# A change to a kernel

A Trainium2 kernel in raw Bass. Each change is traced through the code before it is run; then its result is given, and at the end why.

## The inputs

From the reference program:

~~~python
D_MODEL = 1024
BATCH = 1
SEQ = 512
DEPTH = 2
GRID_W = 64
CTX_LEN = 256
N_BRANCH = 4
BRANCH_W = D_MODEL // 2
GDN_HEADS = 4
GDN_DK = BRANCH_W // GDN_HEADS
GDN_DV = BRANCH_W // GDN_HEADS
GDN_CONV = 4
GDN_CHUNK = 64
HY_W = BRANCH_W
HY_ORDER = 2
HY_CONV = 3
HY_EMB = 33
HY_BANDS = (HY_EMB - 1) // 2
HY_FH = 64
HY_DECAY_TARGET = 1e-2
HY_FAST_PCT = 0.3
HY_SLOW_PCT = 1.5
HY_MIN_DECAY = math.log(HY_DECAY_TARGET) / HY_SLOW_PCT
HY_MAX_DECAY = math.log(HY_DECAY_TARGET) / HY_FAST_PCT
GQA_HEADS = 4
GQA_KV = 2
GQA_HD = BRANCH_W // GQA_HEADS
DIFF_HEADS = 4
DIFF_HD = BRANCH_W // DIFF_HEADS
DIFF_QK = DIFF_HD // 2
Q_BLOCK = 128
ROPE_THETA = 10000.0
EPS = 1e-6
ALPHA = (2.0 * DEPTH) ** 0.25
BETA = (8.0 * DEPTH) ** -0.25
N_IN = (3 * GDN_HEADS * GDN_DK + 4 * GDN_HEADS + BRANCH_W + 4 * HY_W + 2 * GQA_HEADS * GQA_HD + 2 * GQA_KV * GQA_HD
        + 4 * DIFF_HEADS * DIFF_QK + DIFF_HEADS * DIFF_HD + BRANCH_W + N_BRANCH * D_MODEL)
F32 = jnp.float32
~~~

The reference program's inputs, by name, type and shape:

~~~text
x: float32 [1, 512, 1024]
c: float32 [1, 1024]
ctx: float32 [1, 256, 1024]
c_ctx: float32 [1024]
w_ada: float32 [2, 1024, 3072]
b_ada: float32 [2, 3072]
w_in: float32 [2, 1024, 11792]
gdn_conv: float32 [2, 4, 1536]
gdn_a_log: float32 [2, 2, 4]
gdn_dt_bias: float32 [2, 2, 4]
gdn_norm: float32 [2, 128]
hy_conv: float32 [2, 3, 1536]
hy_w1: float32 [2, 33, 64]
hy_b1: float32 [2, 64]
hy_w2: float32 [2, 64, 64]
hy_b2: float32 [2, 64]
hy_w3: float32 [2, 64, 64]
hy_b3: float32 [2, 64]
hy_w4: float32 [2, 64, 2048]
hy_freq: float32 [2, 64]
hy_bias: float32 [2, 2, 512]
gqa_qn: float32 [2, 128]
gqa_kn: float32 [2, 128]
diff_lam: float32 [2, 4, 64]
diff_norm: float32 [2, 128]
w_br: float32 [2, 4, 512, 1024]
w_out: float32 [2, 1024, 1024]
ln_g: float32 [2, 1024]
ln_b: float32 [2, 1024]
~~~

## The kernel

This version passes the check below. Parts that the changes do not touch are left out, as marked.

~~~python
import math
from contextlib import ExitStack
import numpy as np
import concourse.bass as bass
from concourse import mybir
D = 1024
LAT, CTX = 512, 256
TOK = LAT + CTX
DEPTH = 2
BW = D // 2
HEADS, HD = 4, 128
KV = 2
# ... lines 13 to 16 left out
ALPHA = (2.0 * DEPTH) ** 0.25
P = 128
KT = D // P
LT, CT = LAT // P, CTX // P
NT = LT + CT
BT = BW // P
# ... lines 23 to 28 stand in the diff
PAR_GC, PAR_HC, PAR_QN, PAR_KN, PAR_GN, PAR_DN, PAR_AL, PAR_DT, PAR_LAM, PAR_B, PAR_FR, NPAR = (
    0, 48, 84, 85, 86, 87, 88, 96, 104, 360, 363, 364)
C_ID, C_LE, C_GT, C_GE, C_LT, C_ONE, C_SWAP, C_EPS = range(8)
# ... lines 32 to 34 left out
ALU, ACT, AX = mybir.AluOpType, mybir.ActivationFunctionType, mybir.AxisListType
# ... lines 36 to 49 left out
def opening(l):
    if l == 0:
        yield "net", 0, 0
        for q in range(4):
            yield "ada", 0, q
        yield "net", 1, 0
# ... lines 56 to 59 left out
        yield "net", 2, 0
# ... lines 61 to 139 left out
    yield "put", 0, 0
# ... lines 141 to 145 left out
    yield "put", 0, 1
# ... lines 147 to 156 left out
    yield "put", 1, 0
    yield "blk", 1, 1
    yield "u", 5, 0
    yield "u", 6, 0
    yield "u", 7, 0
# ... lines 162 to 176 stand in the diff
                if h and 1 <= at < (4 if l == 0 else 3):
                    yield "nrm", at - 1, 0
# ... lines 179 to 191 stand in the diff
    s = []
    for kind, a, b in opening(l):
        if kind == "ada":
# ... lines 195 to 197 left out
    for n, b in enumerate(BRANCHES):
        gates = [("w", O_MG + D * n + P * d) for d in range(8)]
        if b == "gdn":
            s += [("w", O_GDN + P * j) for j in range(12)] + gates[:7]
        if b == "hyena":
            first = [O_HY + 1024, O_HY, O_HY + 512]
            s += [("w", first[0])]
            for o in range(2):
                s += [("w", first[o] + P * j) for j in range(1, 4)] + [gates.pop(0)]
                for kind, st, m in convolution(l):
                    if kind == "gate":
                        s += [gates.pop(0)]
                    elif kind == "next":
                        s += [("w", first[o + 1])]
                    else:
                        s += [(kind, st, m)]
            s += [("w", first[2] + P * j) for j in range(1, 4)] + gates[:1]
# ... lines 215 to 227 left out
RAW_DUE = [16 * sum(RAW_DMAS[s % RAW:s + 1:RAW]) for s in range(len(STREAM))]
INV_AT = [i for i, x in enumerate(STREAM) if x[1] == "inv"]
LAYER_AT = [sum(x[0] < l for x in STREAM) for l in range(DEPTH)]
class Lane:
    def __init__(self, eng, sems):
        self.eng, self.sems = eng, sems
        self.made, self.due, self.pieces, self.owner = {}, {}, 0, {}
    def done(self, ins, name):
        ins.then_inc(self.sems[name], 1)
        self.made[name] = self.made.get(name, 0) + 1
    def own(self, name):
        self.eng.wait_ge(self.sems[name], self.made[name])
    def step(self, ins, name):
        self.done(ins, name)
        self.own(name)
    def take(self, name, n=1):
        self.due[name] = self.due.get(name, 0) + n
        self.eng.wait_ge(self.sems[name], self.due[name])
# ... lines 246 to 254 left out
def trunk(nc, A, out):
    es = ExitStack()
    with es:
        def sb(name, shape, dt=f32, stack=es):
            return stack.enter_context(nc.sbuf_tensor("t_" + name, shape, dt))
        names = ("stream_used", "w_hi", "w_ready", "fence_pe", "fence_act", "fence_dve", "act_step", "dve_step",
                 "ada_silu", "ada_row", "ada_t", "ada_mod",
                 "f_mlp", "f_arg", "f_sin", "f_h4", "f_sd", "f_w4", "f_fo", "f_oc", "f_stage",
                 "ln_var", "ln_sd", "ln_n", "ln_x", "ln_t", "ln_u", "ln_split",
# ... lines 264 to 269 left out
                 "on_ss", "on_sd", "on_x", "on_t", "on_ok",
                 "mg_sil", "mg_y", "mg_sg", "mg_br", "mg_acc", "gl_mm", "gl_ev",
                 "hy_z1", "hy_tr", "hy_z", "hy_fo", "hy_oc", "hy_ps", "hy_h", "hy_y", "hy_inv",
# ... lines 273 to 279 stand in the diff
        raw_ld = [es.enter_context(nc.semaphore(f"raw_ld{i}")) for i in range(RAW)]
        ht_ld = [es.enter_context(nc.semaphore(f"ht_ld{i}")) for i in range(3)]
        hs_ld = [es.enter_context(nc.semaphore(f"hs_ld{i}")) for i in range(2)]
# ... lines 283 to 285 left out
        logits = nc.dram_tensor("gate_logits", (DEPTH, 4, KT, P, TOK), f32, kind="Internal").ap()
        ps = es.enter_context(nc.psum_tensor("ps", [P, 8, 512], f32))
# ... lines 288 to 292 left out
        with ExitStack() as m:
            early = sb("early", [P, KT * TOK], stack=m)
        u_hi = sb("u_hi", [P, KT, TOK], f32r)
        with ExitStack() as m:
            u_lo = sb("u_lo", [P, KT, TOK], f32r, m)
        net = sb("net", [P, KT * TOK])
        acc = sb("acc", [P, KT * TOK])
        acc_f = acc[:, :].rearrange("p (k t) -> p k t", k=KT)
        acc_t = acc[:, :].rearrange("p (i d) -> p i d", i=NT)
# ... lines 302 to 309 left out
        grow = sb("grow", [2, D])
        sel = sb("sel", [2, 2, P])
        cs = sb("cs", [P, KT, 2])
        oT = sb("oT", [P, BT, TOK])
# ... lines 314 to 320 left out
        fz = net[0:33, 0:TOK]
        farg = net[0:64, TOK:2 * TOK]
        fk = net[0:64, 2 * TOK:3 * TOK]
        fmid = net[0:64, 3 * TOK:4 * TOK]
        mlpw = net[0:64, 4 * TOK:4 * TOK + 192]
        oT_flat = oT[:, :, :].rearrange("p a b -> p (a b)")
        fact = net[0:64, 4 * TOK + 192:5 * TOK + 192]
        w4 = net[0:64, 5 * TOK + 192:5 * TOK + 192 + 2048]
        abT = oT_flat[0:16, 2048:2048 + TOK]
        m_buf = oT_flat[:, 0:2 * BW].rearrange("p (d w) -> p d w", d=2)
        g_gst = oT_flat[:, 2 * BW:4 * BW].rearrange("p (d w) -> p d w", d=2)
# ... lines 332 to 341 stand in the diff
        row0 = early[0:1, 4096:4096 + BW]
        w4d = early[0:64, 4608:5632].rearrange("p (o w) -> p o w", o=2)
        uf = oT_flat[:, 0:2 * TOK].rearrange("p (a t) -> p a t", a=2)
        with ExitStack() as m:
            qT, kT = sb("g_qT", [P, HEADS, TOK], stack=m), sb("g_kT", [P, HEADS, TOK], stack=m)
            gtok = sb("gtok", [P, NT, BW], stack=m)
            state = sb("state", [P, 2, BW], stack=m)
# ... lines 349 to 353 left out
            with ExitStack() as m2:
# ... lines 355 to 357 left out
                wab = sb("wab", [P, KT * 16], stack=m2)
                wab_hi, wab_lo = sb("wab_hi", [P, KT * 16], f32r, m2), sb("wab_lo", [P, KT * 16], f32r, m2)
            with ExitStack() as m2:
                grp = sb("grp", [P, 2, 7, BW], stack=m2)
        ktok = acc[:, 0:NT * BW].rearrange("p (i w) -> p i w", i=NT)
        vtok = acc[:, NT * BW:2 * NT * BW].rearrange("p (i w) -> p i w", i=NT)
        with ExitStack() as m:
            z = sb("z", [P, NT, BW], stack=m)
            y = sb("y", [P, 2, 4 * BW], stack=m)
            hring = sb("hring", [P, 2, 2, 2, BW], stack=m)
            hcv_all = sb("hcv", [P, 4 * BW], stack=m)
            h_odd = sb("h_odd", [P, 2, BW], stack=m)
            h_gst = sb("h_gst", [P, 2, BW], stack=m)
# ... lines 371 to 373 left out
        with ExitStack() as m:
            aq = sb("aq", [P, HEADS, TOK], stack=m)
            ak = sb("ak", [P, HEADS, TOK], stack=m)
            av = sb("av", [P, NT, BW], stack=m)
            atok = sb("atok", [P, NT, BW], stack=m)
# ... lines 379 to 386 left out
            a_gst = sb("a_gst", [P, 2, BW], stack=m)
        with ExitStack() as m:
            b_hi, b_lo = sb("b_hi", [P, BT, TOK], f32r, m), sb("b_lo", [P, BT, TOK], f32r, m)
            sil = sb("sil", [P, 2, TOK], stack=m)
# ... lines 391 to 402 stand in the diff
        def tiles(full):
            return NT if full else LT
        def streams(l):
            return ((0, 0, LT), (1, LT, CT))[:2 - l]
# ... lines 407 to 416 left out
        def filter_inputs(l):
            yield w4, A["hy_w4"][l]
            for t0, nt in ((0, LT), (LT, CT)):
# ... lines 420 to 424 left out
        def residual(l, i):
            src = A["h1"] if l else A["x"] if i < LT else A["ctx"]
            r0 = P * (i if l or i < LT else i - LT)
# ... lines 428 to 433 stand in the diff
        FENCES = 10
        HS_DONE = (6, 10)
        def groups(l):
# ... lines 437 to 452 left out
        def items(l):
            return [(h, q) for h in range(HEADS) for q in range(tiles(l == 0))]
        def keys(q):
            return (0, TOK) if q < LT else (LAT, TOK)
# ... lines 457 to 461 left out
        def gate_units(l):
            return KT * len(segs(l == 0))
        WOVEN, LAST_TILES = KT - 1, 2
# ... lines 465 to 477 left out
        def _(sp):
            at, spectra = [0], [0]
            def load(dst, src, name):
                sp.dma_start(dst, src).then_inc(sems[name], 16)
            def pieces(n):
                for _ in range(n):
                    s = at[0]
                    if s >= RAW:
                        if IS_RAW[s - RAW]:
                            sp.wait_ge(sems["stream_used"], s - RAW + 1)
                        else:
                            sp.wait_ge(sems["w_ready"], CONV_OF[s - RAW] + 1)
                    x, dst = source(STREAM[s]), raw[:, s % RAW, :]
                    if STREAM[s][1] == "fwd":
                        nt = CT if STREAM[s][2] else LT
                        x = x.rearrange("p (c t f) -> p c t f", c=2, t=nt)
                        y = dst[:, 0:2 * nt * P].rearrange("p (r c h f) -> p r c h f", r=2, c=2, h=nt // 2)
                        for half in range(2):
                            for r in range(2):
                                sp.dma_start(y[64 * half:64 * half + 64, r, :, :, :], x[r:P:2, :, half:nt:2, :])\
                                    .then_inc(raw_ld[s % RAW], 16)
                    elif STREAM[s][1] == "inv" and STREAM[s][2]:
                        sp.dma_start(dst[:, 0:2 * CTX], x).then_inc(raw_ld[s % RAW], 16)
                    else:
                        sp.dma_start(dst, x).then_inc(raw_ld[s % RAW], 16)
                    at[0] += 1
            def fenced(n):
                for w in ("pe", "act", "dve"):
                    sp.wait_ge(sems["fence_" + w], n)
            def spectrum(l, st, o, m):
                i = spectra[0]
                if i >= 2:
                    sp.wait_ge(sems["hy_h"], i - 1)
                for a in range(2):
                    sp.dma_start(hring[:, i % 2, :, a, :], A["hs"][l, st, o, 2 * m + a]).then_inc(hs_ld[i % 2], 16)
                spectra[0] += 1
            def skip_tile(l, i):
                n = (NT if l else 0) + i
                if i >= 3:
                    sp.wait_ge(sems["wo_h"], n - 2)
                sp.dma_start(htile[:, n % 3, :], residual(l, i)).then_inc(ht_ld[n % 3], 16)
# ... lines 519 to 525 stand in the diff
                for a, b in segs(l == 0):
                    u = stored[0]
                    sp.wait_ge(sems["gl_ev"], u + 1)
                    stage = (g_gst, h_gst, a_gst, a_gst)[n]
                    sp.dma_start(logits[l, n, j, :, a:b], stage[:, u % 2, 0:b - a]).then_inc(gl_st[u % 2], 16)
                    stored[0] += 1
            def gate_loads(l, n):
                for i in range(2):
                    sp.wait_ge(gl_st[i], 16 * ((stored[0] + 1 - i) // 2))
                w = TOK if l == 0 else LAT
                for d in range(KT):
                    if d < WOVEN:
                        sp.dma_start(sg[:, d, 0:w], logits[l, n, d, :, 0:w]).then_inc(sg_ld[d // 4], 16)
# ... lines 539 to 544 left out
            def open_loads(l):
                for kind, a, b in opening(l):
                    if kind == "ada" and (a, b) in ((0, 3), (1, 0), (2, 0), (3, 0), (4, 0), (5, 0)):
                        if a >= 2:
                            sp.wait_ge(sems["ada_row"], 6 * l + a - 1)
                        elif a == 0 and l:
                            sp.wait_ge(sems["wo_t"], 2 * NT)
                        sp.dma_start(bada[:, a % 2, :], A["b_ada"][l][:, a * 512:(a + 1) * 512]).then_inc(bada_ld[a % 2], 16)
# ... lines 553 to 555 left out
            for l in range(DEPTH):
# ... lines 557 to 570 left out
                for i in range(2):
                    sp.wait_ge(hs_st[i], 16 * HS_DONE[l])
# ... lines 573 to 613 left out
                load(lng[:, :, :], A["ln"][l], "ld_ln")
                if l:
                    sp.wait_ge(sems["st_h"], 16 * NT)
# ... lines 617 to 620 left out
                for i in range(3, tiles(l == 0)):
# ... lines 622 to 624 left out
            sp.wait_ge(sems["st_h"], 16 * (NT + LT))
        @block.gpsimd
        def _(pool):
            for c, s in enumerate(CONV_AT):
                pool.wait_ge(sems["w_hi"], c + 1)
                pool.tensor_tensor(wlo[:, c % CONV, :], raw[:, s % RAW, :], whi[:, c % CONV, :].bitcast(f32),
# ... lines 631 to 637 stand in the diff
        @block.tensor
        def _(pe):
            ln = Lane(pe, sems)
            at, nslot, spectra, freed, owner = [0], [0], [0], {}, {}
            def claim(*banks):
                for b in banks:
                    if b in owner:
                        name, n = owner.pop(b)
                        pe.wait_ge(sems[name], n)
            def lend(name, *banks):
                freed[name] = freed.get(name, 0) + 1
                for b in banks:
                    owner[b] = (name, freed[name])
            def piece():
                s = at[0]
                at[0] += 1
# ... lines 654 to 659 left out
            def mm3(o, lh, ll, rh, rl, first, last):
                pe.matmul(o, lh, rh, start=first, stop=False)
                pe.matmul(o, lh, rl, start=False, stop=False)
                return pe.matmul(o, ll, rh, start=False, stop=last)
            def heads(bank, lhs, rhs):
                for h in range(HEADS):
                    c = slice(h * P, (h + 1) * P)
                    last = pe.matmul(ps[:, bank, c], lhs(h, c), rhs(h, c), start=True, stop=True)
                return last
            def turn(bank, src):
                for h in range(HEADS):
                    last = pe.transpose(ps[:, bank, h * P:(h + 1) * P], src[:, h * P:(h + 1) * P], ident)
                return last
            def project(full, reader, first=False):
                i = nslot[0] % 2
                nslot[0] += 1
                claim(2 * i, 2 * i + 1)
                hi, lo = piece()
                for k in range(KT):
                    if first:
                        ln.take("ln_split")
                    for a, b in segs(full):
                        last = mm3(slot(i)[:, a:b], hi[:, k * P:(k + 1) * P], lo[:, k * P:(k + 1) * P],
                                   u_hi[:, k, a:b], u_lo[:, k, a:b], k == 0, k == KT - 1)
                ln.done(last, "stream_used")
                lend(reader, 2 * i, 2 * i + 1)
            def gate_steps(l, banks):
                x = 0
                for j in range(WOVEN):
                    hi, lo = piece()
                    for a, b in segs(l == 0):
                        bank = banks[x % len(banks)]
# ... lines 692 to 851 left out
            def gdn_scan(l):
# ... lines 853 to 880 left out
                def within_chunk(d):
                    ln.take("g_at_ok")
                    claim(6)
                    ln.done(heads(6, lambda h, c: grp[:, d, 6, c], lambda h, c: grp[:, d, 0, c]), "g_oa")
                    lend("g_o2", 6)
# ... lines 886 to 889 left out
                for t in range(NT):
                    cc = [chunk(t, d) for d in range(2)]
                    outs = [l == 0 or c < LT for c in cc]
                    for lv in range(1, LEVELS):
# ... lines 894 to 937 left out
                        if lv == 2:
                            for d in range(2):
                                if outs[d]:
                                    ln.take("g_a")
                                    claim(3 * d)
# ... lines 943 to 947 left out
                    for d in range(2):
# ... lines 949 to 951 left out
                        claim(B + 2)
# ... lines 953 to 955 left out
                    for d in range(2):
                        B, tok = 3 * d, slice(cc[d] * P, (cc[d] + 1) * P)
                        if outs[d]:
                            claim(B)
# ... lines 960 to 963 left out
                    for d in range(2):
                        ln.take("g_vn_ok")
                        if t + 1 < NT:
                            ln.take("g_ktail")
                            claim(3 * d + 2)
                            ln.done(heads(3 * d + 2, lambda h, c: ktail[:, d, c], lambda h, c: grp[:, d, 0, c]), "g_su")
                            lend("g_s", 3 * d + 2)
                    for d in range(2):
                        if outs[d] and (d == 0 or t + 1 == NT):
                            within_chunk(d)
                    yield
            def out_norm(l, tok):
# ... lines 976 to 984 stand in the diff
                ln.take("mg_y", BT)
                for p in range(4):
                    hi, lo = piece()
                    for dd in range(2):
                        i = 2 + dd
                        claim(2 * i, 2 * i + 1)
                        for k in range(BT):
                            for a, b in segs(full):
                                c0 = (dd * BT + k) * P
                                last = mm3(slot(i)[:, a:b], hi[:, c0:c0 + P], lo[:, c0:c0 + P],
                                           b_hi[:, k, a:b], b_lo[:, k, a:b], k == 0, k == BT - 1)
                        ln.done(last, "stream_used" if dd else "mg_br")
                        lend("mg_acc", 2 * i, 2 * i + 1)
            def hyena(l):
                full = l == 0
                def to_tok(o, j, conv):
# ... lines 1001 to 1004 left out
                    spread(lambda t: parity_block(hcv[:, j % 2, :], 0, LT, t) if t < LT else
                           parity_block(hcv[:, j % 2, :], LAT, CT, t - LT), tiles(full), 2, "hy_tr", "hy_z")
                gates = gate_steps(l, hyena_banks(l))
                project(full, "cv_done")
                for o in range(2):
                    for j in range(1, 4):
                        project(full, "cv_done")
# ... lines 1012 to 1016 left out
                    for kind, st, m in convolution(l):
                        t0, nt = (LT, CT) if st else (0, LT)
# ... lines 1019 to 1021 left out
                        elif kind == "next":
                            project(full, "cv_done")
# ... lines 1024 to 1057 left out
            def attend(l, diff):
# ... lines 1059 to 1092 left out
                def scores(n):
                    h, q = its[n]
                    ka, kb = keys(q)
                    for c in range(nh):
                        i = (n * nh + c) % 2
                        claim(2 * i, 2 * i + 1)
                        r = slice(64 * c, 64 * c + 64) if diff else slice(0, P)
# ... lines 1100 to 1105 left out
                def turn_probs(n):
                    nk = (keys(its[n][1])[1] - keys(its[n][1])[0]) // P
                    ln.take("at_norm")
                    claim(4, 5)
                    for t in range(nk):
                        last = pe.transpose(slot(2)[:, t * P:(t + 1) * P],
                                            prob[:, n * nh % (2 * nh), t * P:(t + 1) * P], ident)
                    ln.done(last, "at_pt")
                    lend("at_pt_ok", 4, 5)
                def weigh(n):
# ... lines 1116 to 1119 left out
                    claim(b)
# ... lines 1121 to 1130 left out
                def main():
# ... lines 1132 to 1135 left out
                    scores(0)
                    yield
                    for n in range(len(its)):
# ... lines 1139 to 1160 stand in the diff
                        h, n = a // 2, a % 2
                        if a == 0:
                            ln.take("wo_in", 2)
                        hi, lo = piece()
                        for x, i in enumerate(halves(l)[h]):
                            bank = out_bank(l, h, n, x)
                            if b == 0:
# ... lines 1168 to 1174 stand in the diff
                    if kind == "evac":
                        for x in range(len(halves(l)[a])):
                            lend("wo_t", out_bank(l, a, b, x))
            for l in range(DEPTH):
                open_layer(l)
                fence(ln, "pe")
                steps = gate_steps(l, scan_banks(l))
# ... lines 1182 to 1191 stand in the diff
                merge(l)
                fence(ln, "pe")
                attend(l, False)
                fence(ln, "pe")
# ... lines 1196 to 1205 stand in the diff
        def _(act):
            ln = Lane(act, sems)
            nslot, stage, high, units, odd, used = [0], [0], [0], [0], [0], [0]
            def split_next():
# ... lines 1210 to 1213 left out
                act.activation(whi[:, c % CONV, :], raw[:, s % RAW, :], ACT.Copy).then_inc(sems["w_hi"], 1)
# ... lines 1215 to 1228 left out
            def gate_evacs(l, banks, stage):
                x = 0
                for j in range(WOVEN):
                    for a, b in segs(l == 0):
                        bank, u = banks[x % len(banks)], units[0]
# ... lines 1234 to 1242 left out
                        ln.done(run(stage[:, u % 2, 0:b - a], ps[:, bank, 0:b - a], ACT.Copy), "gl_ev")
# ... lines 1244 to 1271 left out
            def run(o, i, f, **kw):
                return act.activation(o, i, f, **kw)
# ... lines 1274 to 1286 left out
            def open_layer(l):
                if l == 0:
# ... lines 1289 to 1291 left out
                    act.dma_start(sel[:, :, :], A["sel"]).then_inc(sems["ld_const"], 16)
# ... lines 1293 to 1295 left out
                for kind, a, b in opening(l):
                    if kind == "net":
                        sine(l, a)
                        if a == 1:
                            for i in range(NT):
                                act.dma_start(acc_t[:, i, :], residual(l, i)).then_inc(sems["ld_h"], 16)
# ... lines 1302 to 1314 left out
                    if kind == "put":
# ... lines 1316 to 1318 left out
                        for i in range(2):
                            act.dma_start(A["hs"][l, st, o, 2 * b + i],
                                          hstage[:, n % 2, i, :].rearrange("p (a b) -> p a b", a=2)).then_inc(hs_st[n % 2], 16)
# ... lines 1322 to 1326 left out
                    if kind == "stat":
                        if l:
                            ln.take("wo_out")
                            act.dma_start(A["h1"][P * a:P * a + P, :], acc_t[:, a, :]).then_inc(sems["st_h"], 16)
# ... lines 1331 to 1466 left out
            def merge(l, n):
                w = width(l == 0)
                for j in range(BT):
                    pieces_used()
                    s = next_slot()
                    if j >= 2:
                        act.wait_ge(sems["mg_y"], ln.due.get("mg_y", 0) + j - 1)
                    ln.done(run(sil[:, j % 2, 0:w], s[:, 0:w], ACT.Silu), "mg_sil")
                ln.due["mg_y"] = ln.due.get("mg_y", 0) + BT
                for d in range(WOVEN):
                    act.wait_ge(sg_ld[d // 4], (16 * (WOVEN - 4) if d // 4 else 64) * (4 * l + n + 1))
                    ln.done(run(sg[:, d, 0:w], sg[:, d, 0:w], ACT.Sigmoid), "mg_sg")
                pieces_used()
                ln.done(run(sg[:, WOVEN, 0:w], next_slot()[:, 0:w], ACT.Sigmoid), "mg_sg")
                pieces_used(4)
# ... lines 1482 to 1492 left out
            def hyena(l):
# ... lines 1494 to 1500 left out
                for o in range(2):
# ... lines 1502 to 1508 left out
                    for kind, st, m in convolution(l):
# ... lines 1510 to 1522 left out
                        else:
                            pieces_used(1, False)
                            if m == frequencies(st) - 1:
                                for j in range(4):
                                    o0 = inverse_at(st, j)
                                    ins = run(oT[:, j, t0 * P:(t0 + nt) * P].rearrange("p (s r) -> p r s", r=2),
# ... lines 1529 to 1536 left out
            def attend(l, diff):
# ... lines 1538 to 1593 left out
                def put(n):
                    nk = keys(its[n][1])[1] - keys(its[n][1])[0]
                    ln.take("at_pt")
                    if n >= 2:
                        act.wait_ge(sems["at_pv"], pv0 + n - 1)
                    ln.done(run(pT[:, n % 2, 0:nk], slot(2)[:, 0:nk], ACT.Copy), "at_pt_ok")
                pt0, pv0 = ln.due.get("at_pt", 0), ln.due.get("at_pv", 0)
                def main():
# ... lines 1602 to 1605 left out
                    exps(0)
                    yield
                    for n in range(len(its)):
# ... lines 1609 to 1616 stand in the diff
                ln.due["at_pv"] = pv0 + len(its)
# ... lines 1618 to 1633 stand in the diff
            for l in range(DEPTH):
                open_layer(l)
                fence(ln, "act")
# ... lines 1637 to 1642 left out
                merge(l, 0)
# ... lines 1644 to 1646 left out
                merge(l, 1)
# ... lines 1648 to 1650 left out
                merge(l, 2)
# ... lines 1652 to 1655 left out
                merge(l, 3)
# ... lines 1657 to 1659 left out
        def _(dve):
# ... lines 1661 to 1667 left out
            def tt(o, a, b, op):
                return dve.tensor_tensor(o, a, b, op)
# ... lines 1670 to 1673 left out
            def stt(o, a, s, b, op0, op1):
                return dve.scalar_tensor_tensor(out=o, in0=a, scalar=s, in1=b, op0=op0, op1=op1)
            def step(ins):
                ln.step(ins, "dve_step")
            def split(x, hi, lo, name):
                step(dve.tensor_copy(hi, x))
                ln.done(tt(lo, x, hi.bitcast(f32), ALU.subtract), name)
            def layer_stats(x, st, m, name):
                for a in range(2):
                    last = dve.bn_stats(st[:, a, :], x[:, a * 512:(a + 1) * 512])
                step(last)
                ln.done(dve.bn_aggr(m, st[:, :, :]), name)
            def reduced(l, at_slot):
# ... lines 1687 to 1690 left out
                step(ts(a, slot(at_slot)[0:64, 0:w], par[0:64, PAR_B + i:PAR_B + i + 1], par[0:64, PAR_FR:PAR_FR + 1],
                        ALU.add, ALU.mult))
                step(ts(k, a, 1.0 / (2 * math.pi), MAGIC, ALU.mult, ALU.add))
                step(ts(k, k, MAGIC, None, ALU.subtract))
                for c in TWO_PI_PARTS:
                    step(stt(a, k, -c, a, ALU.mult, ALU.add))
                ln.done(ts(a, a, 3.1415925, -3.1415925, ALU.min, ALU.max), "f_arg")
            def row(l, n):
                dve.wait_ge(bada_ld[n % 2], 16 * (3 * l + n // 2 + 1))
                dst = mrow[:, n % 2, :] if n < 4 else grow[:, (n - 4) * 512:(n - 3) * 512]
                ln.done(tt(dst, ps[0:2, 6 + n % 2, :], bada[:, n % 2, :], ALU.add), "ada_row")
            def modulation(n):
# ... lines 1703 to 1706 left out
                else:
                    ln.done(ts(mod[:, 4 * n:4 * n + 4, :], t, 1.0, None, ALU.add), "ada_mod")
# ... lines 1709 to 1711 left out
                ln.done(ts(nmr[:, n, i:i + 1], v[:, i, 0:1], r[:, i:i + 1], -1.0, ALU.mult, ALU.mult), "ln_n")
            def summed(l, i):
                n = (NT if l else 0) + i
# ... lines 1715 to 1720 stand in the diff
                ln.done(tt(x, x, lng[:, 0, :], ALU.mult), "wo_g")
            def sum_weights(l):
# ... lines 1723 to 1725 left out
                step(tt(w[:, :, 0, :], w[:, :, 0, :], w[:, :, 1, :], ALU.add))
                ln.done(dve.tensor_copy(w[:, :, 1, :], w4d), "f_w4")
            def open_layer(l):
                g = groups(l)
                dve.wait_ge(sems["ld_par"], 16 * (l + 1))
                def taps(x, t):
# ... lines 1732 to 1734 left out
                    ln.done(tt(y, ps[:, b0:b0 + 2, :], dec[:, t0 + t, :].unsqueeze(1).broadcast_to([P, 2, BW]), ALU.mult),
                            "f_sd")
                    if t == 0:
                        ln.own("f_sd")
                        step(tt(row0, y[0:1, 0, :], y[0:1, 1, :], ALU.add))
                        step(stt(y[0:1, 0, :], row0, 0.5, hyb[:, o * BW:(o + 1) * BW], ALU.mult, ALU.add))
                        step(ts(y[0:1, 1, :], row0, 0.5, None, ALU.mult))
                for kind, a, b in opening(l):
                    if kind == "net":
# ... lines 1744 to 1784 left out
            def conv(s, cv, full, taps, c0, signal):
                ln.take("cv_tap")
                todo = [(a, b, x) for x in range(taps) if x != 1 for a, b in segs(full)]
                for n, (a, b, x) in enumerate(todo):
                    w = par[:, c0 + x:c0 + x + 1]
                    if x == 0:
                        ins = stt(cv[:, a + 1:b], s[:, a:b - 1], w, cv[:, a + 1:b], ALU.mult, ALU.add)
                    else:
                        ins = stt(cv[:, a:b - x + 1], s[:, a + x - 1:b], w, cv[:, a:b - x + 1], ALU.mult, ALU.add)
# ... lines 1794 to 1869 left out
            def gdn_scan(l):
# ... lines 1871 to 1907 left out
                def within_chunk(t, d):
                    c = chunk(t, d)
                    if l == 0 or c < LT:
                        ln.take("g_oa")
                        ln.step(tt(gtok[:, c, :], ps[:, 6, :], gtok[:, c, :], ALU.add), "g_o2")
# ... lines 1913 to 1919 left out
                for t in range(NT):
                    cc = [chunk(t, d) for d in range(2)]
                    outs = [l == 0 or c < LT for c in cc]
                    for lv in range(1, LEVELS):
# ... lines 1924 to 1936 left out
                        if lv == 1:
                            if t:
                                within_chunk(t - 1, 1)
                            for d in range(2):
                                if outs[d]:
                                    B, c = 3 * d, cc[d]
                                    ln.take("g_qk")
                                    step(each(lambda h, s: stt(grp[:, d, 0, s], ps[:, B, s],
# ... lines 1945 to 1953 left out
                        if lv == LEVELS - 2:
                            for d in range(2):
# ... lines 1956 to 1959 left out
                                ln.done(each(lambda h, s: stt(grp[:, d, 0, s], ps[:, 3 * d + 2, s],
                                                              gsc[:, 3, i0 + h:i0 + h + 1], grp[:, d, 0, s],
                                                              ALU.mult, ALU.add)), "g_r")
# ... lines 1963 to 1969 left out
                    if t + 1 < NT:
                        for d in range(2):
                            i0 = cc[d] * 8 + d * 4
                            ln.take("g_su")
                            ln.step(each(lambda h, s: stt(state[:, d, s], state[:, d, s],
                                                          ec[:, 4, i0 + h:i0 + h + 1], ps[:, 3 * d + 2, s],
# ... lines 1976 to 1983 stand in the diff
                for i in range(nt):
                    step(tt(tmp, tok[:, i, :], tok[:, i, :], ALU.mult))
                    ins = dve.tensor_reduce(ss[:, 0, i * HEADS:(i + 1) * HEADS], by_head(tmp), AX.X, ALU.add)
                    if i == nt - 1:
                        ln.done(ins, "on_ss")
                    else:
                        step(ins)
                ln.take("on_sd")
                step(dve.reciprocal(ss[:, 1, 0:nt * HEADS], ss[:, 1, 0:nt * HEADS]))
                for i in range(nt):
# ... lines 1994 to 2000 stand in the diff
                    nslot[0] += 1
                    ln.take("mg_sil")
                    step(tt(yv[:, 0:w], oT[:, j, 0:w], sil[:, j % 2, 0:w], ALU.mult))
                    step(dve.tensor_copy(b_hi[:, j, 0:w], yv[:, 0:w]))
                    ln.step(tt(b_lo[:, j, 0:w], yv[:, 0:w], b_hi[:, j, 0:w].bitcast(f32), ALU.subtract), "mg_y")
                ln.skip(1)
                nslot[0] += 1
                for p in range(4):
                    ln.take("mg_sg", 2)
                    for dd in range(2):
                        k, s = 2 * p + dd, slot(2 + dd)
                        if dd:
                            ln.piece()
                        else:
                            ln.take("mg_br")
                        if first:
                            ln.done(tt(acc_f[:, k, 0:w], s[:, 0:w], sg[:, k, 0:w], ALU.mult), "mg_acc")
# ... lines 2018 to 2023 stand in the diff
                nt = tiles(full)
                for o in range(2):
# ... lines 2026 to 2033 left out
                    for kind, st, m in convolution(l):
# ... lines 2035 to 2041 left out
                        tt(hv[:, :, 0, :], ps[:, 0:2, :], h_odd[:, :, :], ALU.add)
# ... lines 2043 to 2050 left out
                        step(tt(hw[:, 1, :, :], hw[:, 1, :, :], vs, ALU.add))
# ... lines 2052 to 2054 left out
                        tt(yv2[:, 0, :, :], hw[:, :, 0, :], hw[:, :, 1, :], ALU.add)
# ... lines 2056 to 2064 left out
            def attend(l, diff):
# ... lines 2066 to 2130 left out
                def normalise(n):
                    h, q = its[n]
                    nk = keys(q)[1] - keys(q)[0]
                    for c in range(nh):
# ... lines 2135 to 2139 left out
                        if c:
                            step(ts(r, r, lam[:, 5:6], None, ALU.mult))
                            ln.done(stt(p0, p1, r, p0, ALU.mult, ALU.add), "at_norm")
# ... lines 2143 to 2158 left out
                        results(n - 1)
                results(len(its) - 1)
                ln.own("at_o")
# ... lines 2162 to 2171 stand in the diff
                    if kind == "net":
                        reduced(l + 1, 3)
                    if kind == "w4":
                        sum_weights(l + 1)
                    if kind == "out" and b < 3:
# ... lines 2177 to 2187 stand in the diff
                    if kind == "sum":
                        summed(l, a)
                    if kind == "nrm":
                        unit_factors(wmv, wrs, a, 0)
                    if kind == "gain":
                        gained(a)
            for l in range(DEPTH):
# ... lines 2195 to 2201 left out
                merge(l, True)
# ... lines 2203 to 2205 left out
                merge(l, False)
                fence(ln, "dve")
                attend(l, False)
                fence(ln, "dve")
                merge(l, False)
                fence(ln, "dve")
# ... lines 2212 to 2218 stand in the diff
    f = np.float32
    t = {}
    eye = np.eye(P, dtype=f)
# ... lines 2222 to 2237 left out
    sel = np.zeros((2, 2, P), f)
    sel[0, 0], sel[1, 1] = 1.0, 1.0
    t["sel"] = sel
# ... lines 2241 to 2252 left out
    deltas = np.abs(np.linspace(lo, hi, BW, dtype=f))
# ... lines 2254 to 2320 left out
~~~

## The check

Each version is built for the chip and then run in the instruction-level simulator with its race detector on. The run must end, and the outputs must be finite and agree with the reference within bounds. A version can fail by a data race, a semaphore race, a deadlock, NaN or inf, wrong values, a read of memory that it has not written, or a refusal by the build. The simulator fills memory that was never written with NaN and refuses most reads of bytes that still belong to an earlier tile. The race detector takes semaphore waits and drains, with what follows from them, as order. Queue order serves between TensorE's matmuls and transposes, except in the row-tile case below; on another engine it does not order a compute instruction's write after an earlier compute instruction's read, whatever the distance. It also counts as data races, when nothing orders them, two engines on one PSUM bank and 32-partition quadrant, reads included; two matmuls from different row tiles of one tiling mode into one bank and quadrant; and two Pool instructions in which different Q7 cores both read or both write the same 16 partitions, the cores being counted from each operand's start partition. A wait on an engine's compute instruction covers its earlier compute instructions. Most reads of SBUF or PSUM bytes last written under another tensor's name are refused, padding included.

## Change 1, to the kernel above

~~~diff
--- before.py
+++ after.py
@@ -23,6 +23,7 @@
 RAW, CONV = 3, 3
 LEVELS = 7
 IN_DVE = 4
+EARLY = 3
 O_GDN, O_AB, O_GG, O_HY, O_HG = 0, 1536, 1552, 2064, 3600
 O_GQ, O_GK, O_GV, O_GQG = 4112, 4624, 4880, 5136
 O_DQ, O_DK, O_DV, O_DG, O_MG = 5648, 6160, 6672, 7184, 7696
@@ -162,15 +163,17 @@
     yield "put", 1, 1
 def projecting(l):
     if l == 0:
-        yield "net", 0, 0
+        nets = {0: 0, 3: 1, 5: 2}
     for h in range(2):
         for n in range(2):
             for q in range(4):
                 yield "out", 2 * h + n, q
                 at = 4 * n + q
-                if l == 0 and h == 0 and at in (2, 5):
-                    yield "net", 1 + at // 5, 0
-                if l == 0 and h == 0 and at == 7:
+                if h == 0 and at == 0:
+                    yield "gb", 0, 0
+                if l == 0 and h == 0 and at in nets:
+                    yield "net", nets[at], 0
+                if l == 0 and h == 0 and at == 1:
                     yield "w4", 0, 0
                 if h and at < (3 if l == 0 else 2):
                     yield "sum", at, 0
@@ -179,13 +182,19 @@
                 if h and 2 <= at < (5 if l == 0 else 4):
                     yield "gain", at - 2, 0
             yield "evac", h, n
+            if l and h and n == 0:
+                yield "part", 2, 0
+                yield "part", 3, 0
     if l:
-        yield "sum", 2, 0
-        yield "sum", 3, 0
+        yield "end", 2, 1
+        yield "part", 2, 1
+        yield "end", 3, 1
         yield "nrm", 2, 0
+        yield "part", 3, 1
         yield "nrm", 3, 0
         yield "gain", 2, 0
         yield "gain", 3, 0
+        yield "add", 3, 0
 def halves(l):
     return ((0, 1, 2), (3, 4, 5)) if l == 0 else ((0, 1), (2, 3))
 def stream_of(l):
@@ -273,7 +282,7 @@
                  "at_xw", "at_sq", "at_sw", "at_sum", "at_rs", "at_qk", "at_vc", "at_vt", "at_vtok",
                  "at_ssq", "at_ssd", "at_sc",
                  "at_s", "at_max", "at_exp", "at_norm", "at_pt", "at_pt_ok", "at_pv", "at_o",
-                 "wo_in", "wo_gb", "wo_gb_ok", "wo_t", "wo_h", "wo_x", "wo_g", "wo_out",
+                 "wo_in", "wo_gb", "wo_gb_ok", "wo_t", "wo_h", "wo_x", "wo_g", "wo_out", "wo_end",
                  "ld_c", "ld_const", "ld_mlp", "ld_filter", "ld_par", "ld_h", "ld_ab", "ld_tab", "ld_ln", "st_h")
         sems = {n: es.enter_context(nc.semaphore(n)) for n in names}
         bada_ld = [es.enter_context(nc.semaphore(f"bada_ld{i}")) for i in range(2)]
@@ -332,10 +341,10 @@
         ktail = oT_flat[:, 4 * BW:6 * BW].rearrange("p (d w) -> p d w", d=2)
         with ExitStack() as m:
             sd = sb("sd", [P, 2, 2, 4, BW], stack=m)
-            hstage = sb("hstage", [P, 2, 2, 1024], stack=m)
+            sd_ctx = sb("sd_ctx", [P, 2, 2, 2, BW], stack=m)
             mrow = sb("mrow", [2, 2, 512], stack=m)
             bada = sb("bada", [2, 2, 512], stack=m)
-            sd_ctx = sb("sd_ctx", [P, 2, 2, 2, BW], stack=m)
+            hstage = sb("hstage", [P, 2, 2, 1024], stack=m)
             craw = sb("craw", [P, KT, 2], stack=m)
         dec = early[:, 0:NT * BW].rearrange("p (i w) -> p i w", i=NT)
         hyb = early[0:1, 3072:4096]
@@ -391,12 +400,17 @@
             yv = sb("yv", [P, TOK], stack=m)
             sg = sb("sg", [P, KT, TOK], stack=m)
         with ExitStack() as m:
-            m_hi, m_lo = sb("m_hi", [P, KT, TOK], f32r, m), sb("m_lo", [P, KT, TOK], f32r, m)
-            gb = sb("gb", [P, 2, D], stack=m)
-            lng = sb("lng", [P, 2, D], stack=m)
+            mb_hi = sb("mb_hi", [P, KT - EARLY, TOK], f32r, m)
+            mb_lo = sb("mb_lo", [P, KT - EARLY, TOK], f32r, m)
             wst = sb("wst", [P, NT, 2, 6], stack=m)
             wmv = sb("wmv", [P, NT, 2], stack=m)
             wrs = sb("wrs", [P, NT], stack=m)
+            sb("pad_wrs", [P, 416], stack=m)
+            gb = sb("gb", [P, 2, D], stack=m)
+            lng = sb("lng", [P, 2, D], stack=m)
+            sb("pad_lng", [P, 2304], stack=m)
+            ma_hi = sb("ma_hi", [P, EARLY, TOK], f32r, m)
+            ma_lo = sb("ma_lo", [P, EARLY, TOK], f32r, m)
         htile = oT[:, :, :].rearrange("p a b -> p (a b)").rearrange("p (i d) -> p i d", i=3)
         def segs(full):
             return ((0, LAT), (LAT, TOK)) if full else ((0, LAT),)
@@ -428,6 +442,10 @@
             return src[r0:r0 + P, :]
         def out_bank(l, h, n, x):
             return 3 * n + x if l == 0 else 4 * h + 2 * n + x
+        def mixed(k, w):
+            if k < EARLY:
+                return ma_hi[:, k, w], ma_lo[:, k, w]
+            return mb_hi[:, k - EARLY, w], mb_lo[:, k - EARLY, w]
         def taps_of(l, x):
             st, _, _, o = groups(l)[x]
             return (sd_ctx if st else sd)[:, o, :, :, :]
@@ -519,7 +537,10 @@
             def outputs(l):
                 for i in range(tiles(l == 0)):
                     dst = A["h1"] if l == 0 else out
-                    sp.wait_ge(sems["wo_out"], (NT if l else 0) + i + 1)
+                    if l and i == LT - 1:
+                        sp.wait_ge(sems["wo_end"], 1)
+                    else:
+                        sp.wait_ge(sems["wo_out"], (NT if l else 0) + i + 1)
                     sp.dma_start(dst[P * i:P * i + P, :], acc_t[:, i, :]).then_inc(sems["st_h"], 16)
             stored = [0]
             def gate_stores(l, n, j):
@@ -631,7 +652,7 @@
                                    ALU.subtract).then_inc(sems["w_ready"], 1)
                 l = STREAM[s][0]
                 if s + 1 == len(STREAM) or STREAM[s + 1][0] != l:
-                    for i in range(tiles(l == 0)):
+                    for i in range(NT if l == 0 else LT - 1):
                         pool.wait_ge(sems["wo_g"], (NT if l else 0) + i + 1)
                         pool.tensor_tensor(acc_t[:, i, :], acc_t[:, i, :], lng[:, 1, :], ALU.add)\
                             .then_inc(sems["wo_out"], 1)
@@ -976,9 +997,9 @@
                 ln.take("on_x", tiles(l == 0))
                 for h in range(HEADS):
                     spread(lambda t: tok[:, t, h * P:(h + 1) * P], tiles(l == 0), 2 + h % 2, "on_t", "on_ok")
-            def merge(l, begun=0):
+            def merge(l):
                 full = l == 0
-                for j in range(begun, BT):
+                for j in range(BT):
                     project(full, "mg_sil")
                 freed["mg_sg"] = freed.get("mg_sg", 0) + WOVEN
                 project(full, "mg_sg")
@@ -1139,22 +1160,23 @@
                         if n + 1 < len(its):
                             scores(n + 1)
                         yield
+                        turn_probs(n)
+                        yield
                         if n:
                             weigh(n - 1)
-                        yield
-                        turn_probs(n)
                         yield
                     weigh(len(its) - 1)
                 between(l, main(), gate_steps(l, (7,)), 3 * len(its) + 2, WOVEN - (LAST_TILES if diff else 0))
             def project_out(l):
                 full = l == 0
-                for r in range(2 if full else 1):
-                    for n in range(2):
-                        claim(6 + n)
-                        ln.done(pe.matmul(ps[:, 6 + n, :], sel[:, r, :], grow[:, n * 512:(n + 1) * 512],
-                                          start=True, stop=True), "wo_gb")
-                        lend("wo_gb_ok", 6 + n)
                 for kind, a, b in projecting(l):
+                    if kind == "gb":
+                        for r in range(2 if full else 1):
+                            for n in range(2):
+                                claim(6 + n)
+                                ln.done(pe.matmul(ps[:, 6 + n, :], sel[:, r, :], grow[:, n * 512:(n + 1) * 512],
+                                                  start=True, stop=True), "wo_gb")
+                                lend("wo_gb_ok", 6 + n)
                     if kind == "net":
                         network(l + 1, a, 3)
                     if kind == "out":
@@ -1168,7 +1190,7 @@
                                 claim(bank)
                             for kk in range(2):
                                 k = 2 * b + kk
-                                last = mm3(ps[:, bank, :], m_hi[:, k, i * P:(i + 1) * P], m_lo[:, k, i * P:(i + 1) * P],
+                                last = mm3(ps[:, bank, :], *mixed(k, slice(i * P, (i + 1) * P)),
                                            hi[:, kk * 512:(kk + 1) * 512], lo[:, kk * 512:(kk + 1) * 512],
                                            k == 0, k == KT - 1)
                         ln.done(last, "stream_used")
@@ -1182,10 +1204,9 @@
                 gdn_project(l, steps)
                 fence(ln, "pe")
                 weave(l, gdn_scan(l), steps, SCAN_PHASES, WOVEN - LAST_TILES - 1)
-                project(l == 0, "mg_sil")
                 out_norm(l, gtok)
                 fence(ln, "pe")
-                merge(l, 1)
+                merge(l)
                 fence(ln, "pe")
                 hyena(l)
                 fence(ln, "pe")
@@ -1196,10 +1217,9 @@
                 merge(l)
                 fence(ln, "pe")
                 attend(l, True)
-                project(l == 0, "mg_sil")
                 out_norm(l, atok)
                 fence(ln, "pe")
-                merge(l, 1)
+                merge(l)
                 fence(ln, "pe")
                 project_out(l)
         @block.scalar
@@ -1609,8 +1629,8 @@
                         if n + 1 < len(its):
                             exps(n + 1)
                         yield
+                        put(n)
                         yield
-                        put(n)
                         yield
                 evacs = gate_evacs(l, (7,), a_gst)
                 between(l, main(), evacs, 3 * len(its) + 2, WOVEN - (LAST_TILES if diff else 0))
@@ -1618,16 +1638,17 @@
                 return evacs
             def project_out(l):
                 full = l == 0
-                for r in range(2 if full else 1):
-                    for n in range(2):
-                        ln.take("wo_gb")
-                        ln.done(run(gb[:, r, n * 512:(n + 1) * 512], ps[:, 6 + n, :], ACT.Copy), "wo_gb_ok")
                 for kind, a, b in projecting(l):
+                    if kind == "gb":
+                        for r in range(2 if full else 1):
+                            for n in range(2):
+                                ln.take("wo_gb")
+                                ln.done(run(gb[:, r, n * 512:(n + 1) * 512], ps[:, 6 + n, :], ACT.Copy), "wo_gb_ok")
                     if kind == "net":
                         sine(l + 1, a)
                     if kind == "out":
                         pieces_used()
-                    if kind == "sum":
+                    if kind == "sum" or (kind == "part" and b):
                         deviation(wmv[:, a, 1:2], wrs[:, a:a + 1])
                     if kind == "nrm":
                         normed(a, wrs, 0, "wo_x")
@@ -1715,6 +1736,18 @@
                 dve.wait_ge(ht_ld[n % 3], 16 * (n // 3 + 1))
                 ln.step(stt(acc_t[:, i, :], htile[:, n % 3, :], ALPHA, acc_t[:, i, :], ALU.mult, ALU.add), "wo_h")
                 layer_stats(acc_t[:, i, :], wst[:, i, :, :], wmv[:, i, :], "ln_var")
+            def evacuated(l, i, b, h, x):
+                c = slice(b * 512, (b + 1) * 512)
+                ln.done(tt(acc_t[:, i, c], ps[:, out_bank(l, h, b, x), :], gb[:, 0 if i < LT else 1, c], ALU.mult), "wo_t")
+            def part_summed(l, i, b):
+                c = slice(b * 512, (b + 1) * 512)
+                n = NT + i
+                dve.wait_ge(ht_ld[n % 3], 16 * (n // 3 + 1))
+                ln.own("wo_t")
+                step(stt(acc_t[:, i, c], htile[:, n % 3, c], ALPHA, acc_t[:, i, c], ALU.mult, ALU.add))
+                step(dve.bn_stats(wst[:, i, b, :], acc_t[:, i, c]))
+                if b:
+                    ln.done(dve.bn_aggr(wmv[:, i, :], wst[:, i, :, :]), "ln_var")
             def gained(i):
                 ln.take("wo_x")
                 x = acc_t[:, i, :]
@@ -1976,8 +2009,8 @@
                                                           ALU.mult, ALU.add)), "g_s")
                     for d in range(2):
                         between_chunks(t, d)
-                        if d == 0 or t + 1 == NT:
-                            within_chunk(t, d)
+                    for d in range(2 if t + 1 == NT else 1):
+                        within_chunk(t, d)
                 ln.skip(WOVEN)
             def out_norm(l, tok, ss, tmp):
                 nt = tiles(l == 0)
@@ -1994,7 +2027,7 @@
                     x = by_head(tok[:, i, :])
                     r = ss[:, 1, i * HEADS:(i + 1) * HEADS].unsqueeze(2).broadcast_to([P, HEADS, P])
                     ln.done(tt(x, x, r, ALU.mult), "on_x")
-            def merge(l, first):
+            def merge(l, first, last=False):
                 w = width(l == 0)
                 for j in range(BT):
                     ln.skip(1)
@@ -2018,6 +2051,8 @@
                         else:
                             step(tt(yv[:, 0:w], s[:, 0:w], sg[:, k, 0:w], ALU.mult))
                             ln.step(tt(acc_f[:, k, 0:w], acc_f[:, k, 0:w], yv[:, 0:w], ALU.add), "mg_acc")
+                            if last and k < EARLY:
+                                split(acc_f[:, k, 0:w], *mixed(k, slice(0, w)), "wo_in")
             def hyena(l):
                 full = l == 0
                 w = width(full)
@@ -2162,10 +2197,9 @@
             def project_out(l):
                 full = l == 0
                 w = width(full)
-                for k in range(KT):
-                    split(acc_f[:, k, 0:w], m_hi[:, k, 0:w], m_lo[:, k, 0:w], "wo_in")
+                for k in range(EARLY, KT):
+                    split(acc_f[:, k, 0:w], *mixed(k, slice(0, w)), "wo_in")
                 ln.own("wo_in")
-                ln.take("wo_gb_ok", 4 if full else 2)
                 if l + 1 < DEPTH:
                     dve.wait_ge(sems["ld_par"], 16 * (l + 2))
                 for kind, a, b in projecting(l):
@@ -2177,11 +2211,18 @@
                         ln.skip(1)
                     if kind == "out" and b == 3:
                         ln.piece()
-                    if kind == "evac":
+                    if kind == "end":
+                        evacuated(l, a, b, 1, a - 2)
+                    if kind == "part":
+                        part_summed(l, a, b)
+                    if kind == "add":
+                        ln.own("wo_g")
+                        ln.done(tt(acc_t[:, a, :], acc_t[:, a, :], lng[:, 1, :], ALU.add), "wo_end")
+                    if kind == "evac" and not (l and a and b):
+                        if a == 0 and b == 0:
+                            ln.take("wo_gb_ok", 4 if full else 2)
                         for x, i in enumerate(halves(l)[a]):
-                            ins = tt(acc_t[:, i, b * 512:(b + 1) * 512], ps[:, out_bank(l, a, b, x), :],
-                                     gb[:, 0 if i < LT else 1, b * 512:(b + 1) * 512], ALU.mult)
-                            ln.done(ins, "wo_t")
+                            evacuated(l, i, b, a, x)
                         if b:
                             ln.own("wo_t")
                             dve.wait_ge(sems["ld_ln"], 16 * (l + 1))
@@ -2212,7 +2253,7 @@
                 attend(l, True)
                 out_norm(l, atok, ass, prob[:, 0, 0:BW])
                 fence(ln, "dve")
-                merge(l, False)
+                merge(l, False, True)
                 fence(ln, "dve")
                 project_out(l)
 def shape_tables():
~~~

### Trace

**1. Hunks.**
- `EARLY = 3`.
- `projecting`: `gb` after the first `out`; nets at `at` 0, 3, 5; `w4` at 1; layer 1 gets `part`, `end`, `add`.
- Semaphore `wo_end` is added.
- `hstage` and `sd_ctx` swap places.
- The last arena becomes `mb_*`, stats, pad, `gb`, `lng`, pad, `ma_*`, with `mixed` picking the operand.
- `outputs` and the Pool loop: layer 1 tile 3 leaves Pool.
- PE: the early `project` goes, `merge` starts at 0, `turn_probs` precedes `weigh`, `gb` is inside the loop.
- ACT: `put(n)` one yield earlier; `gb` and `part` handled.
- DVE: `evacuated`, `part_summed`, `add`; scan tail reordered; `split` of k < 3 inside the last merge.

**2. Arena bytes.** The merge arena is `b_hi` and `b_lo` 24576, `sil` 6144, `yv` 3072 (to 33792), `sg` 24576 (to 58368). In the new arena, `mb_*` take 2·5·768·4 = 30720 and `wst` 288 (31008). With 32-byte padding, `wmv` ends at 31072 and `wrs` at 31104. The pad of 1664 ends at 32768, `gb` at 40960, `lng` at 49152, the pad of 9216 at 58368. So `ma_hi` starts exactly where `sg` ends, and `ma_lo` ends at 76800. Without padding the start would be 58344, inside `sg[7]`'s last six floats. Would that hurt? `split` runs for k = 0..2 while `sg[7]` is still to be used, so yes. The allocator's rounding is unprinted; the pad of 416 lands on 32768 only under 32-byte rounding. The arena total cannot be formed, since lines 379 to 386 and others are left out.

**3. Early split against older users.** Bytes 58368 to 76800 were the tail of the attend arena, including possibly `a_gst`. Could SP still be storing from `a_gst`? `gate_loads` waits both `gl_st[i]` for all stores before loading `sg`; ACT waits `sg_ld` and then signals `mg_sg`; DVE does `ln.take("mg_sg", 2)` before k = 0. The chain is whole. `prob` and `ass` were used in `out_norm`; fences stand between that and merge on PE and DVE.

**4. wo_in counts.** Merge signals k = 0, 1, 2; `project_out` signals k = 3..7: eight per layer, ascending. PE takes two for each `b` while `a == 0`, also eight. `split` follows `ln.step(... "mg_acc")`, so its input has landed; its own hi copy is stepped before lo reads it. `ln.own("wo_in")` waits for all eight before any `acc_t` write aliases `acc_f`. Operands remain f32r in SBUF, and `mixed(k, ...)` indexes `mb` at 0..4. Nothing is open here.

**5. gb and nets.** Layer 0 output banks in half 0 are 0..5; layer 1's are 0..3. The gb matmuls use 6 and 7, each with `start=True`. For r = 1, `claim(6 + n)` waits `wo_gb_ok`. ACT reaches its copies after one `pieces_used()`, whose PE `stream_used` precedes gb. Then `network(1, 0, 3)` uses slot 3, banks 6 and 7, after the lend. DVE skips `gb`, runs `reduced`, and takes `wo_gb_ok` 4 (layer 1: 2) before evac(0,0). In layer 1 half 1 `n == 1`, banks 6 and 7 are claimed after `wo_gb_ok`. ACT writes `gb` over `yv` and `sg` only after the merge fence. The nets still come in order 0, 1, 2.

`w4` runs at `at` 1 rather than 7. It works in `net` and `early`, the bytes of `u_lo` and `u_hi`, whose last projections precede the fence. The lines loading the filter are left out; PE output matmuls up to `at` 3 ask DVE for nothing, so an early wait there does not by itself hold up the stream.

**6. Swap of hstage.** Opening layout now: `sd` 0 to 32768, `sd_ctx` to 49152, `mrow` to 53248, `bada` to 57344, `hstage` to 73728. In layer 1's opening, `sd` covers `mb_*` and the statistics. DVE writes `sd`, having passed the last evacs (PE done), and its part over the statistics having also passed `wo_x` for all six tiles (ACT done with `wrs`). `mrow` and `bada` fall in pad. `hstage` falls on pad and `ma_*`, whose PE reads end before the last evac. `sd_ctx` covers `gb` and `lng`, but `streams(1)` drops context; the list in `groups(l)` is left out. Pool's late read of `lng` is therefore clear of `hstage`, where the old place would have met it.

**7. Layer 1 tail.** After evac(1,0) come part(2,0) and part(3,0). For tile 2, n = 8: slot 2, wait 48, the third load there. For tile 3, n = 9: slot 0, wait 64, the fourth. SP loads n = 9 after `wo_h` ≥ 7, which sum(0) gives, and sum(0) is earlier on DVE. PE then finishes banks 6 and 7 without DVE, so no cycle forms.

end(2,1) reads `out_bank(1, 1, 1, 0)` = 6, end(3,1) reads 7; `ln.piece()` at `b == 3` came before. `part_summed` owns `wo_t`, steps the `stt`, steps `bn_stats`, and for b = 1 aggregates both halves of `wst`, each 512 wide. The skipped evac(1,1) loses an `ld_ln` wait. Is that wait kept? evac(0,1) already waited 32.

ACT runs deviation(2), normed(2), deviation(3), normed(3). DVE runs part(2,1), end(3), nrm 2, part(3,1), nrm 3. Each side's next wait is met by the other's earlier instruction.

**8. Pool and SP end.** `wo_g` in layer 1 goes 7, 8, 9, 10. Pool takes tiles 0..2 at 7..9 and skips tile 3. DVE's add owns `wo_g` = 10 and signals `wo_end` 1; SP waits 7, 8, 9 on `wo_out`, then `wo_end` 1. `st_h` still ends at 16·10. Pool on tile 2 and DVE on tile 3 touch different bytes, both only reading `lng`. Layer 0 keeps six `wo_out` counts.

**9. Attend.** Take n = 2. PE issues scores(3), turn_probs(2), weigh(1). ACT issues exps(3), then put(2) at the second yield, matching PE. put(2) waits `at_pv` ≥ pv0 + 1, weigh(0), issued in iteration 1 before turn_probs(2). weigh(1) needs put(1), already behind it. turn_probs(2) needs normalise(2). DVE's printed loop ends with `results(n - 1)`; if normalise(n) stands before it, as the end placement suggests, nothing waits on weigh(n-1) first. Lines 2143 to 2158 are left out. There are still three yields per n on both engines, so bank 7 gate work stays aligned. At the last n, no scores are issued and a final weigh follows.

**10. Scan tail and early project.** DVE now runs between_chunks(t,0), (t,1), then within_chunk(t,0), plus (t,1) at the end. PE issues its later `g_su` and both output groups before within_chunk, so between_chunks(t,1) does not wait on bank 6's return. Each direction's within still follows its own between. The body of between_chunks is left out. On PE, removing the early `project` leaves four `mg_sil` projects after the fence, the same slots and pieces in the same stream order; ACT's loop over `BT` matches.

**11. Weighing.** No printed line yields a fault. Remaining risks are allocator rounding at 58368, total space, and the hidden bodies in steps 5, 6, 9 and 10. The riskiest new access is the `ma_*` write during merge; `gl_st` to `sg_ld` to `mg_sg` closes it against the old tile, and the 9216-byte pad against `sg`. The forecast is a pass.

Verdict before the run: it passes the check (chance of passing: 77 in 100).

### Result

The version passed the check. It also gave the right result on a Trainium2 chip.

## Why change 1 passed

A near version failed with a data race:

~~~text
RaceCondition: Single-core race (core 0)
WRITE(t_mrow) without proper synchronization with prior op READ(t_lng) which is Pool instruction #132, but this WRITE is only synchronized with Pool instructions through #129.
Prior Instruction I-1416 :  PL TensorTensor wait:S[wo_g]>=3 out=[dt.float32@t_acc_set+2048:[[6144, 128], [1, 1024]]] in=[dt.float32@t_acc_set+2048:[[6144, 128], [1, 1024]], dt.float32@t_lng_set+1024:[[2048, 128], [1, 1024]]] op=AluOpType.add  update:S[wo_out]++1
[cut]
~~~

From that version to this one:

~~~diff
--- before.py
+++ after.py
@@ -406,5 +406,5 @@
             wmv = sb("wmv", [P, NT, 2], stack=m)
             wrs = sb("wrs", [P, NT], stack=m)
-            sb("pad_wrs", [P, 512 - 15 * NT], stack=m)
+            sb("pad_wrs", [P, 416], stack=m)
             gb = sb("gb", [P, 2, D], stack=m)
             lng = sb("lng", [P, 2, D], stack=m)
~~~

The risk is one of placement. In layer 1's opening, `mrow` follows `sd` (32768 bytes) and `sd_ctx` (16384), so it starts at 49152 in its arena. With tensors rounded up to 32 bytes, the new arena reaches 31104 after `wrs`. `sb("pad_wrs", [P, 416], stack=m)` adds 1664 bytes, so `gb` starts at 32768 and `lng` ends at 49152, exactly where `mrow` begins. `pad_lng` then lies under `mrow` and `bada`.

The near version used `512 - 15 * NT`, which is 422 floats or 1688 bytes. That reaches 32768 only if nothing is rounded: 31080 + 1688. With rounding, `lng` ends at 49184, so the last 32 bytes of `lng[:, 1, :]` lie under `mrow`.

The message names that pair: the WRITE of `t_mrow` against Pool's read of `t_lng` in its add for tile 2 (`S[wo_g]>=3`). The writer is likely DVE's `row`. It was ordered with Pool only through #129, before #132.

The rule comes from the message: a write over a dead tile's bytes needs order after that tile's last reader. The 32-byte rounding is inferred from the two runs. Here the bytes no longer meet, so no such wait is needed.

The trace in hindsight. The forecast was right. Step 6 decided it with "`mrow` and `bada` fall in pad" and by following Pool's late read of `lng`. That placement rests on step 2's 32-byte rounding, which step 2 left open and tested only against `sg`. The near run shows that the rounding also decides `mrow` against `lng`, and step 11 ranked `ma_*` as the riskiest access instead.

The pass, together with the near run's race, supports the rounding; it also settles the space doubt. Steps 5, 6, 9 and 10 leaned in part on left-out bodies: the filter load, `groups(l)`, the order of `normalise` and `results`, and `between_chunks`. The run met no fault there. One remark in step 5 is false as worded: up to `at` 3 PE's output matmuls do wait on DVE, through `ln.take("wo_in", 2)`, as step 4 counted. DVE has signalled all eight before its `projecting` loop begins, so the conclusion that an early `w4` wait does not hold them up still stands.

To carry over. When a change places tensors so that a later phase's buffers start exactly where a still-read tensor ends, add up the offsets with the allocator's rounding, and check every late reader of the old tensor, Pool included, against each new writer.
